# A change to a kernel

A Trainium2 kernel in Tile for eight cores. Each change is traced through the code before it is run; then its result is given, and at the end why.

## The inputs

From the reference program:

~~~python
D_MODEL = 2048
BATCH = 1
SEQ = 256
DEPTH = 2
D_CONV = D_MODEL // 2
CONV_WIDTH = 31
D_POOL = D_MODEL // 2
POOL_WINDOWS = (2, 4, 8, 16)
POOL_GROUP = D_POOL // len(POOL_WINDOWS)
D_SHORT = D_MODEL
SHORT_WIDTH = 3
D_FF = -(-8 * D_MODEL // (3 * 256)) * 256
N_EVEN = (DEPTH + 1) // 2
N_ODD = DEPTH // 2
EPS = 1e-6
kernel_name = 'hybrid_conformer_pool_shortconv_block'
_drawn_inputs = setup_float32
def setup_float32(seed: int = 0) -> dict:
    key = jax.random.key(0)
    ks = jax.random.split(key, 20)
    d = D_MODEL
    x = jax.random.normal(ks[0], (BATCH, SEQ, d), jnp.float32)
    mix_norm_e = 1.0 + 0.02 * jax.random.normal(ks[1], (N_EVEN, d), jnp.float32)
    w_in_e = _normal(ks[2], (N_EVEN, d, 2 * D_CONV + D_POOL), d)
    conv_w_e = _normal(ks[3], (N_EVEN, CONV_WIDTH, D_CONV), CONV_WIDTH)
    conv_b_e = 0.02 * jax.random.normal(ks[4], (N_EVEN, D_CONV), jnp.float32)
    ln_g_e = 1.0 + 0.02 * jax.random.normal(ks[5], (N_EVEN, D_CONV), jnp.float32)
    ln_b_e = 0.02 * jax.random.normal(ks[6], (N_EVEN, D_CONV), jnp.float32)
    w_pool_e = _normal(ks[7], (N_EVEN, len(POOL_WINDOWS), POOL_GROUP, POOL_GROUP), POOL_GROUP)
    pool_scale_e = 1.0 + 0.02 * jax.random.normal(ks[8], (N_EVEN, D_POOL), jnp.float32)
    w_out_e = _normal(ks[9], (N_EVEN, D_CONV + D_POOL, d), D_CONV + D_POOL)
    mix_norm_o = 1.0 + 0.02 * jax.random.normal(ks[10], (N_ODD, d), jnp.float32)
    w_in_o = _normal(ks[11], (N_ODD, d, 3 * D_SHORT), d)
    conv_w_o = _normal(ks[12], (N_ODD, SHORT_WIDTH, D_SHORT), SHORT_WIDTH)
    w_out_o = _normal(ks[13], (N_ODD, D_SHORT, d), D_SHORT)
    ffn_norm = 1.0 + 0.02 * jax.random.normal(ks[14], (DEPTH, d), jnp.float32)
    w_gate = _normal(ks[15], (DEPTH, d, D_FF), d)
    w_up = _normal(ks[16], (DEPTH, d, D_FF), d)
    w_down = _normal(ks[17], (DEPTH, D_FF, d), D_FF)
    final_norm = 1.0 + 0.02 * jax.random.normal(ks[18], (d,), jnp.float32)
    return {'x': x, 'mix_norm_e': mix_norm_e, 'w_in_e': w_in_e, 'conv_w_e': conv_w_e,
            'conv_b_e': conv_b_e, 'ln_g_e': ln_g_e, 'ln_b_e': ln_b_e, 'w_pool_e': w_pool_e,
            'pool_scale_e': pool_scale_e, 'w_out_e': w_out_e, 'mix_norm_o': mix_norm_o,
            'w_in_o': w_in_o, 'conv_w_o': conv_w_o, 'w_out_o': w_out_o, 'ffn_norm': ffn_norm,
            'w_gate': w_gate, 'w_up': w_up, 'w_down': w_down, 'final_norm': final_norm}
def setup_float32(seed=0):
    import zlib
    import numpy as np
    out = dict(_drawn_inputs(seed))
    spreads = {}
    factors = {'mix_norm_e': 2.921,
     'ln_g_e': 19.951,
     'ln_b_e': 21.259,
     'pool_scale_e': 4.055,
     'mix_norm_o': 2.696,
     'ffn_norm': 2.831,
     'final_norm': 8.082,
     'conv_b_e': 4.981}
    for name, (base, spread) in spreads.items():
        noise = np.random.default_rng([zlib.crc32(name.encode()), seed]).standard_normal(out[name].shape)
        drawn = base * np.exp(spread * noise) if base else spread * noise
        out[name] = __import__('jax').numpy.asarray(drawn.astype(out[name].dtype))
    for name, factor in factors.items():
        out[name] = (out[name] * factor).astype(out[name].dtype)
    return out
def setup_inputs():
    return {k: jnp.asarray(v).astype(jnp.bfloat16) for k, v in setup_float32(0).items()}
~~~

## The kernel

This version passes the check below.

~~~python
import numpy as np
import concourse.bass as bass
from concourse import mybir
BF = mybir.dt.bfloat16
F32 = mybir.dt.float32
ALU = mybir.AluOpType
ACT = mybir.ActivationFunctionType
S8 = ("core_a", "core_b", "hbm")
T = 128
EPS = 1e-6
def input_shard_spec():
    return {
        "conv_w_e": (None, None, S8),
        "conv_b_e": (None, S8),
        "ln_g_e": (None, S8),
        "ln_b_e": (None, S8),
        "w_pool_e": (None, ("core_a", "core_b"), None, "hbm"),
        "pool_scale_e": (None, S8),
        "w_out_e": (None, None, S8),
        "mix_norm_o": (None, S8),
        "conv_w_o": (None, None, S8),
        "w_out_o": (None, None, S8),
        "ffn_norm": (None, S8),
        "w_gate": (None, None, S8),
        "w_up": (None, None, S8),
        "w_down": (None, None, S8),
        "final_norm": (S8,),
    }
def _bands():
    t = np.arange(256)
    out = np.zeros((8, 128, 2, 256), np.float32)
    for r in range(8):
        w = (2, 4, 8, 16)[r // 2]
        cnt = np.minimum(t + 1, w).astype(np.float32)
        src, dst = t[:, None], t[None, :]
        b = ((src <= dst) & (src > dst - w)) / cnt[None, :] - (src == dst)
        out[r] = b.reshape(2, 128, 256).transpose(1, 0, 2)
    return out
def kernel(tc, ins, outs):
    nc = tc.nc
    out = outs[0]
    import ml_dtypes
    bands = nc.inline_tensor(_bands().astype(ml_dtypes.bfloat16), name="pool_bands")
    ident_d = nc.inline_tensor(np.eye(128).astype(ml_dtypes.bfloat16), name="ident_bf")
    pid = nc.sync.partition_id()
    pe_pid = nc.tensor.partition_id()
    I32 = mybir.dt.int32
    def rsqrt(pool, y, x, shape):
        t = pool.tile(shape, F32, name=f"rsq{shape[1]}")
        nc.vector.tensor_scalar(y.bitcast(I32), x.bitcast(I32), -0.5, float(0x5F376908), op0=ALU.mult, op1=ALU.add)
        for c in (1.5008789, 1.5000006):
            nc.vector.scalar_tensor_tensor(t[:], y, -0.5, y, op0=ALU.mult, op1=ALU.mult)
            nc.vector.tensor_tensor(t[:], t[:], x, op=ALU.mult)
            nc.vector.scalar_tensor_tensor(y, t[:], c, y, op0=ALU.add, op1=ALU.mult)
    loads = []
    window = [1 << 20]
    def wload(o, i, after=None):
        ins_ = nc.sync.dma_start(out=o, in_=i)
        if after is not None:
            tc.add_manual_dep(
                ins_.ins,
                after.ins.name,
                mybir.DependencyInfo(mybir.DependencyClass.Sync, mybir.DependencyReason.DATA),
                reason="hold weight loads behind an exchange",
            )
        size = 2 * int(np.prod(o.shape))
        ahead = size
        for prev, psize in reversed(loads):
            ahead += psize
            if ahead > window[0] + psize:
                tc.add_manual_dep(
                    ins_.ins,
                    prev.ins.name,
                    mybir.DependencyInfo(mybir.DependencyClass.Sync, mybir.DependencyReason.DATA),
                    reason="pace weight loads",
                )
                break
        loads.append((ins_, size))
        return ins_
    with (
        tc.sbuf_pool(name="keep", bufs=1) as keep,
        tc.sbuf_pool(name="tmp", bufs=2) as tmp,
        tc.psum_pool(name="psA", bufs=4) as psA,
        tc.psum_pool(name="psB", bufs=2) as psB,
        tc.psum_pool(name="psC", bufs=2) as psC,
    ):
        ident = keep.tile([128, 128], BF, name="ident")
        identf = keep.tile([128, 128], F32, name="identf")
        ones = keep.tile([128, 128], BF, name="ones")
        ones8s = keep.tile([8, 128], F32, name="ones8s")
        epst = keep.tile([128, 1], F32, name="epst")
        spinw = keep.tile([128, 128], BF, name="spinw")
        warm = keep.tile([128, 1], F32, name="warm")
        vec1 = keep.tile([128, 16], F32, name="vec1")
        vrow1 = keep.tile([16, 128], BF, name="vrow1")
        veca = keep.tile([128, 31], F32, name="veca")
        vrowa = keep.tile([31, 128], BF, name="vrowa")
        NV = 16
        vrow = keep.tile([NV, 128], BF, name="vrow")
        vec = keep.tile([128, NV], F32, name="vec")
        gfin = keep.tile([128, 256], BF, name="gfin")
        h = [keep.tile([128, 2, T], F32, name=f"h{s}") for s in range(2)]
        hg = [keep.tile([128, 2, T], F32, name=f"hg{s}") for s in range(2)]
        htok = [hg[s][:].rearrange("p j t -> p (j t)") for s in range(2)]
        statr = [keep.tile([8, 2 * T], F32, name=f"statr{s}") for s in range(2)]
        pr = [keep.tile([128, 8, T], BF, name=f"pr{s}") for s in range(2)]
        ar = [keep.tile([128, 8, T], BF, name=f"ar{s}") for s in range(2)]
        hr = [[keep.tile([128, 8, 2 * T], BF, name=f"hr0_{s}") for s in range(2)],
              [keep.tile([128, 8, 2 * T + 2], BF, name=f"hr1_{s}") for s in range(2)]]
        hr.append(hr[0])
        sr = [[keep.tile([128, 2 * T], BF, name=f"sr{l}_{s}") for s in range(2)] for l in range(3)]
        fsr = [keep.tile([128, 8, 2], F32, name=f"fsr{s}") for s in range(2)]
        g0r = [keep.tile([128, 8, 3 * T], BF, name=f"g0r{s}") for s in range(2)]
        g1r = [keep.tile([128, 8, 2 * T], BF, name=f"g1r{s}") for s in range(2)]
        ghr = [keep.tile([128, 4, T], BF, name=f"ghr{s}") for s in range(2)]
        yr = [[pr[s], ar[s]] for s in range(2)]
        fr = hr[1]
        shared = [*statr, *pr, *ar, *hr[0], *hr[1], *sr[0], *sr[1], *sr[2], *g0r, *g1r, *ghr, *fsr]
        gu0 = keep.tile([128, 16, 2, 384], BF, name="gu0")
        gu1 = keep.tile([128, 16, 2, 320], BF, name="gu1")
        wd = keep.tile([128, 8, 5, 256], BF, name="wd")
        wdh = keep.tile([128, 4, 256], BF, name="wdh")
        wo_e = keep.tile([128, 16, 256], BF, name="wo_e")
        sem_at = [0]
        NSEM = 30
        with tc.collective(
            replica_groups=[list(range(8))], shared_outs=[t[:] for t in shared], sems=NSEM
        ) as cc, tc.manual_schedule(engines={mybir.EngineType.PE, mybir.EngineType.Pool, mybir.EngineType.DVE, mybir.EngineType.Activation}):
            held = {}
            def bcast(dst, src, pattern, hold=None, flush=True, **kw):
                key = hold if hold is not None else "one"
                if key not in held:
                    held[key] = [cc.sems[sem_at[0]], 0, []]
                    sem_at[0] += 1
                g = held[key]
                g[1] += cc.remote_dma_broadcast_einops(dst, src, remote_sem=g[0], repeat=pattern, **kw)
                g[2].append(dst)
                if flush:
                    cc.wait_inc(g[0], g[1], acquire=g[2])
                    del held[key]
            with tc.sbuf_pool(name="early", bufs=1) as early:
                xt = [early.tile([128, 2048], BF, name=f"xt{s}") for s in range(2)]
                xT = [early.tile([128, 16, T], BF, name=f"xT{s}") for s in range(2)]
                diag = early.tile([128, 31, 128], BF, name="diag")
                wv = early.tile([128, 16, 128], BF, name="wv")
                wg = early.tile([128, 16, 128], BF, name="wg")
                wb = early.tile([128, 16, 256], BF, name="wb")
                wp = early.tile([128, 2, 128], BF, name="wp")
                band = early.tile([128, 2, 256], BF, name="band")
                aext = early.tile([128, 30 + 256], BF, name="aext")
                bt = [early.tile([128, 256], BF, name=f"bt{s}") for s in range(2)]
                x2 = ins["x"][0]
                win = ins["w_in_e"][0]
                def winsec(base):
                    return win[:, bass.ds(pid * 128 + base, 128)].rearrange("(k p) c -> p k c", p=128)
                sc, gp = nc.scalar, nc.gpsimd
                for q in range(2):
                    wload(xt[0][:, 1024 * q:1024 * q + 1024], x2[0:128, 1024 * q:1024 * q + 1024])
                sc.dma_start(out=ident[:], in_=ident_d[:])
                sc.dma_start(out=vrow1[:], in_=ins["mix_norm_e"][0].rearrange("(a b) -> a b", b=128))
                sc.dma_start(out=vrowa[:], in_=ins["conv_w_e"][0])
                nc.vector.memset(spinw[:], 0.0)
                nc.vector.memset(epst[:], EPS)
                nc.vector.memset(warm[:], 0.0)
                sc.activation(warm[:], warm[:], ACT.Sigmoid)
                gp.dma_start(out=vrow[0:1, :], in_=ins["conv_b_e"][:])
                gp.dma_start(out=vrow[1:2, :], in_=ins["ln_g_e"][:])
                gp.dma_start(out=vrow[2:3, :], in_=ins["ln_b_e"][:])
                gp.dma_start(out=vrow[3:4, :], in_=ins["pool_scale_e"][:])
                gp.dma_start(out=vrow[4:8, :], in_=ins["ffn_norm"].rearrange("l (a b) -> (l a) b", b=128))
                gp.dma_start(out=vrow[8:10, :], in_=ins["mix_norm_o"][0].rearrange("(a b) -> a b", b=128))
                gp.dma_start(out=vrow[10:16, :], in_=ins["conv_w_o"][0].rearrange("k (a b) -> (k a) b", b=128))
                wload(wg[:], winsec(1024))
                wload(wv[:], winsec(0))
                wload(xt[1][:], x2[128:256, :])
                wb_d = win[:, bass.ds((pid // 2) * 256 + 2048, 256)].rearrange("(k p) c -> p k c", p=128)
                for k0 in (0, 8):
                    wload(wb[:, k0:k0 + 8, :], wb_d[:, k0:k0 + 8, :])
                wload(band[:], bands[bass.ds(pid, 1)].rearrange("o p s t -> (o p) s t"))
                wload(wp[:], ins["w_pool_e"][0, 0].rearrange("(i p) c -> p i c", p=128))
                window[0] = 704 << 10
                woe = ins["w_out_e"][0].rearrange("(k p) c -> p k c", p=128)
                for k0 in (8, 12, 0, 4):
                    wload(wo_e[:, k0:k0 + 4, :], woe[:, k0:k0 + 4, :])
                KS = [*range(0, 16, 2), *range(1, 16, 2)]
                CHUNKS = ((0, 4), (4, 8), (8, 11), (11, 14), (14, 16))
                def kslice(k0, k1):
                    return slice(KS[k0], KS[k1 - 1] + 1, 2)
                def pieces(chunks):
                    return [(k, min(k + 2, k1)) for k0, k1 in chunks for k in range(k0, k1, 2)]
                def load_g0(l, chunks=CHUNKS, after=None):
                    g_ = ins["w_gate"][l].rearrange("(k p) c -> p k c", p=128)
                    u_ = ins["w_up"][l].rearrange("(k p) c -> p k c", p=128)
                    for k0, k1 in pieces(chunks):
                        ks = kslice(k0, k1)
                        wload(gu0[:, ks, 0, :], g_[:, ks, 0:384], after)
                        wload(gu0[:, ks, 1, :], u_[:, ks, 0:384], after)
                def load_g1(l, chunks, after=None):
                    g_ = ins["w_gate"][l].rearrange("(k p) c -> p k c", p=128)
                    u_ = ins["w_up"][l].rearrange("(k p) c -> p k c", p=128)
                    for k0, k1 in pieces(chunks):
                        ks = kslice(k0, k1)
                        wload(gu1[:, ks, 0, :], g_[:, ks, 384:704], after)
                        wload(gu1[:, ks, 1, :], u_[:, ks, 384:704], after)
                def load_d(l, after=None):
                    d_ = ins["w_down"][l]
                    for r in range(8):
                        for t0, t1 in ((0, 3), (3, 5)):
                            wload(wd[:, r, t0:t1, :], d_[704 * r + 128 * t0:704 * r + 128 * t1, :].rearrange("(t p) c -> p t c", p=128), after)
                    dh = d_.rearrange("(r q) c -> r q c", q=704)[:, 640:704, :]
                    for a in range(4):
                        wload(wdh[:, a, :], dh[:, 16 * a:16 * a + 16, :], after)
                window[0] = 1 << 20
                load_g0(0, CHUNKS[:1])
                window[0] = 704 << 10
                load_g0(0, CHUNKS[1:])
                load_g1(0, CHUNKS)
                window[0] = 1 << 20
                load_d(0)
                window[0] = 704 << 10
                nc.gpsimd.memset(ones[:], 1.0)
                nc.gpsimd.memset(ones8s[:], 1.0 / 1024)
                nc.gpsimd.memset(aext[:, 0:30], 0.0)
                for l in range(3):
                    for s in range(2):
                        nc.gpsimd.memset(sr[l][s][:], 0.0)
                wps = psC.tile([128, 128], F32, name="wps", tag="C")
                def spin(n):
                    for _ in range(n):
                        nc.tensor.matmul(wps[:], spinw[:], spinw[:], start=True, stop=True)
                spin(28)
                dg = [None, None]
                ssqs = [None, None]
                def xsq(s):
                    junk = xT[s][:].rearrange("p k t -> p (k t)")
                    ssq = ssqs[s] = tmp.tile([128, 2], F32, name="ssq")
                    nc.vector.scalar_tensor_tensor(junk[:, 0:1024], xt[s][:, 0:1024], 1.0, xt[s][:, 0:1024], op0=ALU.mult, op1=ALU.mult, accum_out=ssq[:, 0:1])
                    nc.scalar.activation(junk[:, 1024:2048], xt[s][:, 1024:2048], ACT.Square, accum_out=ssq[:, 1:2])
                def xrstd(s):
                    rst = tmp.tile([128, 1], F32, name="rst")
                    nc.vector.tensor_tensor(rst[:], ssqs[s][:, 0:1], ssqs[s][:, 1:2], op=ALU.add)
                    nc.vector.tensor_scalar(rst[:], rst[:], 1.0 / 2048, EPS, op0=ALU.mult, op1=ALU.add)
                    rsq = tmp.tile([128, 1], F32, name="rsq")
                    rsqrt(tmp, rsq[:], rst[:], [128, 1])
                    dg[s] = tmp.tile([128, 128], BF, name="dg")
                    nc.vector.tensor_scalar(dg[s][:], ident[:], rsq[:, 0:1], None, op0=ALU.mult)
                def xtrans(s, banks, on_dve):
                    for k4 in banks:
                        px = psA.tile([128, 4, T], F32, name="px", tag="A")
                        for i in range(4):
                            k = 4 * k4 + i
                            nc.tensor.matmul(px[:, i, :], xt[s][:, 128 * k:128 * k + 128], dg[s][:], start=True, stop=True)
                        if k4 in on_dve:
                            g4 = vec1[:, 4 * k4:4 * k4 + 4].unsqueeze(2).to_broadcast([128, 4, T])
                            nc.vector.tensor_tensor(xT[s][:, 4 * k4:4 * k4 + 4, :], px[:], g4, op=ALU.mult)
                        else:
                            for i in range(4):
                                k = 4 * k4 + i
                                nc.scalar.mul(xT[s][:, k, :], px[:, i, :], vec1[:, k:k + 1])
                def diags(ks, eng):
                    for k in ks:
                        if eng is nc.scalar:
                            eng.mul(diag[:, k, :], ident[:], veca[:, k:k + 1])
                        else:
                            eng.tensor_scalar(diag[:, k, :], ident[:], veca[:, k:k + 1], None, op0=ALU.mult)
                def xown():
                    pxo = psC.tile([128, 2, 2, T], BF, name="pxo", tag="C")
                    for s in range(2):
                        for j in range(2):
                            nc.tensor.transpose(pxo[:, s, j, :], xt[s][:, bass.ds(pe_pid * 256 + 128 * j, 128)], ident[:])
                    for s in range(2):
                        nc.scalar.copy(h[s][:], pxo[:, s])
                def xgain():
                    for s in range(2):
                        for j in range(2):
                            nc.vector.tensor_scalar(hg[s][:, j, :], h[s][:, j, :], gv[:, j:j + 1], None, op0=ALU.mult)
                def gate(s, mid=None):
                    pg = psB.tile([128, T], F32, name="pg", tag="B")
                    for k in range(16):
                        if k == 8 and mid is not None:
                            mid()
                        nc.tensor.matmul(pg[:], wg[:, k, :], xT[s][:, k, :], start=k == 0, stop=k == 15)
                    sg = tmp.tile([128, T], F32, name="sg")
                    nc.scalar.activation(sg[:], pg[:], ACT.Sigmoid)
                    return sg
                def val(s):
                    pv = psB.tile([128, T], F32, name="pv", tag="B")
                    for k in range(16):
                        nc.tensor.matmul(pv[:], wv[:, k, :], xT[s][:, k, :], start=k == 0, stop=k == 15)
                    return pv
                def glu(s, pv, sg):
                    nc.vector.tensor_tensor(aext[:, 30 + T * s:30 + T * s + T], pv[:], sg[:], op=ALU.mult)
                ac = [early.tile([128, T], F32, name=f"ac{s}") for s in range(2)]
                st = [early.tile([128, 2 * T], BF, name=f"st{s}") for s in range(2)]
                lnv = [{} for s in range(2)]
                def conv(s):
                    pc = psC.tile([128, T], F32, name="pc", tag="C")
                    for k in range(31):
                        nc.tensor.matmul(pc[:], diag[:, k, :], aext[:, T * s + k:T * s + k + T], start=k == 0, stop=k == 30)
                    nc.scalar.activation(st[s][:, 0:T], pc[:], ACT.Identity, bias=vec[:, 0:1])
                    nc.scalar.activation(st[s][:, T:2 * T], pc[:], ACT.Square, bias=vec[:, 0:1])
                    nc.vector.tensor_scalar(ac[s][:], pc[:], vec[:, 0:1], None, op0=ALU.add)
                def stats(s):
                    pst = psC.tile([128, 2 * T], F32, name="pst", tag="C")
                    for i in range(2):
                        nc.tensor.matmul(pst[:, T * i:T * i + T], ones[:], st[s][:, T * i:T * i + T], start=True, stop=True)
                    srow = tmp.tile([1, 2 * T], F32, name="srow")
                    nc.scalar.copy(srow[:], pst[0:1, :])
                    bcast(statr[s][:], srow[:], "R p f -> S (R p) f")
                def b_proj(s, mid=None):
                    pb = psB.tile([128, 256], F32, name="pb", tag="B")
                    for k in range(16):
                        if k == 8 and mid is not None:
                            mid()
                        nc.tensor.matmul(pb[:], xT[s][:, k, :], wb[:, k, :], start=k == 0, stop=k == 15)
                    nc.scalar.copy(bt[s][:], pb[:])
                def pool_a(s):
                    pp = psB.tile([128, 2, T], F32, name="pp", tag="B")
                    for i in range(2):
                        for s2 in range(s + 1):
                            nc.tensor.matmul(pp[:, i, :], bt[s2][:, 128 * i:128 * i + 128], band[:, s2, T * s:T * s + T], start=s2 == 0, stop=s2 == s)
                    pl = tmp.tile([128, 2, T], BF, name="pl")
                    nc.scalar.copy(pl[:], pp[:])
                    return pl
                def pool_b(s, pl):
                    pq = psB.tile([128, T], F32, name="pq", tag="B")
                    for i in range(2):
                        nc.tensor.matmul(pq[:], wp[:, i, :], pl[:, i, :], start=i == 0, stop=i == 1)
                    po = tmp.tile([128, T], BF, name="po")
                    nc.scalar.mul(po[:], pq[:], vec[:, 3:4])
                    bcast(pr[s][:], po[:], "R p f -> S p R f")
                def ln_m(s):
                    ps = psC.tile([128, 2 * T], F32, name="pls", tag="C")
                    nc.tensor.matmul(ps[:], ones8s[:], statr[s][:], start=True, stop=True)
                    return ps
                def ln_a(s, ps, m2=None):
                    if m2 is None:
                        m2 = tmp.tile([128, T], F32, name="m2")
                        nc.scalar.activation(m2[:], ps[:, 0:T], ACT.Square)
                    xc = tmp.tile([128, T], F32, name="xc")
                    nc.vector.tensor_tensor(xc[:], ac[s][:], ps[:, 0:T], op=ALU.subtract)
                    va = tmp.tile([128, T], F32, name="va")
                    nc.vector.tensor_tensor(va[:], ps[:, T:2 * T], m2[:], op=ALU.subtract)
                    nc.vector.tensor_scalar(va[:], va[:], 0.0, EPS, op0=ALU.max, op1=ALU.add)
                    sd = tmp.tile([128, T], F32, name="sd")
                    rsqrt(tmp, sd[:], va[:], [128, T])
                    return xc, sd
                def ln_b(s, xc, sd, mid=None):
                    nc.vector.tensor_tensor(xc[:], xc[:], sd[:], op=ALU.mult)
                    sg = tmp.tile([128, T], F32, name="sg2")
                    nc.scalar.activation(sg[:], xc[:], ACT.Sigmoid, scale=vec[:, 1:2], bias=vec[:, 2:3])
                    y = tmp.tile([128, T], F32, name="y")
                    nc.vector.tensor_scalar(y[:], xc[:], vec[:, 1:2], vec[:, 2:3], op0=ALU.mult, op1=ALU.add)
                    if mid is not None:
                        mid()
                    ao = tmp.tile([128, T], BF, name="ao")
                    nc.vector.tensor_tensor(ao[:], y[:], sg[:], op=ALU.mult)
                    bcast(ar[s][:], ao[:], "R p f -> S p R f")
                xsq(0)
                vps1 = psC.tile([128, 16], BF, name="vps1", tag="C")
                nc.tensor.transpose(vps1[:], vrow1[:], ident[0:16, 0:16])
                nc.scalar.copy(vec1[:], vps1[:])
                vpsa = psC.tile([128, 31], BF, name="vpsa", tag="C")
                nc.tensor.transpose(vpsa[:], vrowa[:], ident[0:31, 0:31])
                nc.scalar.copy(veca[:], vpsa[:])
                spin(14)
                xrstd(0)
                diags(range(0, 31, 3), nc.gpsimd)
                diags(range(1, 31, 3), nc.scalar)
                xtrans(0, range(4), (0, 2, 3))
                diags((2, 11, 20, 29), nc.scalar)
                diags((5, 8, 14, 17, 23, 26), nc.vector)
                sg0 = gate(0)
                pv0 = val(0)
                glu(0, pv0, sg0)
                vps = psC.tile([128, NV], BF, name="vps", tag="C")
                nc.tensor.transpose(vps[:], vrow[:], ident[0:NV, 0:NV])
                xsq(1)
                nc.vector.tensor_copy(vec[:], vps[:])
                sq2048 = float(np.sqrt(2048.0))
                gv = keep.tile([128, 6], F32, name="gv")
                xrstd(1)
                conv(0)
                nc.vector.tensor_scalar(gv[:], vec[:, 4:10], sq2048, None, op0=ALU.mult)
                stats(0)
                xtrans(1, (0, 1, 2), (0, 1))
                lnst = []
                def pls0():
                    ps = ln_m(0)
                    m2 = tmp.tile([128, T], F32, name="m2")
                    nc.scalar.activation(m2[:], ps[:, 0:T], ACT.Square)
                    xtrans(1, (3,), ())
                    lnst.extend(ln_a(0, ps, m2))
                b_proj(0, pls0)
                pl0 = pool_a(0)
                sg1 = gate(1, lambda: pool_b(0, pl0))
                pv1 = val(1)
                ln_b(0, *lnst)
                glu(1, pv1, sg1)
                xown()
                conv(1)
                xgain()
                nc.gpsimd.tensor_copy(identf[:], ident[:])
                GC = (0, 4, 2)
                sent = [None]
                def resid(s, po, l, split=False, mid=None):
                    hb = tmp.tile([128, 2, T], BF, name="hb")
                    for j in range(2):
                        p_ = po[j][:] if split else po[:, j, :]
                        sent[0] = nc.vector.scalar_tensor_tensor(hb[:, j, :], p_, gv[:, GC[l] + j:GC[l] + j + 1], hg[s][:, j, :], op0=ALU.mult, op1=ALU.add)
                        if split:
                            bcast(hr[l][s][:, :, T * j:T * j + T], hb[:, j, :], "R p f -> S p R f", hold=None if s == 0 else "hb", flush=s == 0 or j == 1)
                    if mid is not None:
                        mid()
                    if split:
                        for j in range(2):
                            nc.vector.tensor_tensor(h[s][:, j, :], h[s][:, j, :], po[j][:], op=ALU.add)
                    else:
                        bcast(hr[l][s][:, :, 0:2 * T], hb[:].rearrange("p j t -> p (j t)"), "R p f -> S p R f")
                        nc.vector.tensor_tensor(h[s][:], h[s][:], po[:], op=ALU.add)
                    hq = tmp.tile([128, 2, T], BF, name="hq", tag="hq")
                    nc.scalar.activation(hq[:], h[s][:], ACT.Square)
                    def send():
                        pss = psC.tile([128, T], F32, name="pss", tag="C")
                        for j in range(2):
                            nc.tensor.matmul(pss[:], ones[:], hq[:, j, :], start=j == 0, stop=j == 1)
                        srow = tmp.tile([1, 2 * T], BF, name="srow2")
                        nc.vector.tensor_copy(srow[:, 0:T], pss[0:1, :])
                        nc.vector.tensor_tensor(srow[:, T:2 * T], pss[0:1, :], srow[:, 0:T], op=ALU.subtract)
                        bcast(sr[l][s][0:8, :], srow[:], "R p f -> S (R p) f")
                        if l < 2:
                            for j in range(2):
                                nc.vector.tensor_scalar(hg[s][:, j, :], h[s][:, j, :], gv[:, GC[l + 1] + j:GC[l + 1] + j + 1], None, op0=ALU.mult)
                    return send
                def rnorm(l, s):
                    pr_ = psC.tile([128, T], F32, name="prn", tag="C")
                    for i in range(2):
                        nc.tensor.matmul(pr_[:], ones[:], sr[l][s][:, T * i:T * i + T], start=i == 0, stop=i == 1)
                    R = tmp.tile([128, T], F32, name="R")
                    vs = tmp.tile([128, T], F32, name="vs")
                    nc.vector.tensor_scalar(vs[:], pr_[:], 2048 * EPS, None, op0=ALU.add)
                    rsqrt(tmp, R[:], vs[:], [128, T])
                    return R
                def hk(l, s, k):
                    return hr[l][s][:, k // 2, T * (k % 2):T * (k % 2) + T]
                def bc3(R, n):
                    return R[:].unsqueeze(1).to_broadcast([128, n, T])
                def gu_group0(l, s, mid):
                    pg = psA.tile([128, 3, T], F32, name="pg0", tag="A")
                    pu = psA.tile([128, 3, T], F32, name="pu0", tag="A")
                    for q, (k0, k1) in enumerate(CHUNKS):
                        for i, ps in enumerate((pg, pu)):
                            for m in range(3):
                                for k in KS[k0:k1]:
                                    nc.tensor.matmul(ps[:, m, :], gu0[:, k, i, 128 * m:128 * m + 128], hk(l, s, k), start=k == 0 and m == 0, stop=k == 15 and m == 2)
                        for f in mid.get(q, ()):
                            f()
                    R = Rs[s]
                    gr = tmp.tile([128, 3, T], BF, name="gr")
                    nc.vector.tensor_tensor(gr[:], pg[:], bc3(R, 3), op=ALU.mult)
                    nc.scalar.activation(gr[:], gr[:], ACT.Silu)
                    ur = tmp.tile([128, 3, T], BF, name="ur")
                    nc.vector.tensor_tensor(ur[:], pu[:], bc3(R, 3), op=ALU.mult)
                    nc.vector.tensor_tensor(ur[:], ur[:], gr[:], op=ALU.mult)
                    bcast(g0r[s][:], ur[:].rearrange("p m t -> p (m t)"), "R p f -> S p R f", hold=s, flush=False)
                def gu_group1(l, s, R, mid={}):
                    pg = psA.tile([128, 3, T], F32, name="pg1", tag="A")
                    pu = psA.tile([128, 2, T], F32, name="pu1", tag="A")
                    for q, (k0, k1) in enumerate(CHUNKS):
                        for i, ps in enumerate((pg, pu)):
                            for m in range(2):
                                for k in KS[k0:k1]:
                                    nc.tensor.matmul(ps[:, m, :], gu1[:, k, i, 128 * m:128 * m + 128], hk(l, s, k), start=k == 0 and m == 0, stop=i == 1 and k == 15 and m == 1)
                        for f in mid.get(q, ()):
                            f()
                    for k in range(16):
                        for i in range(2):
                            nc.tensor.matmul(pg[64 * i:64 * i + 64, 2, :], gu1[:, k, i, 256:320], hk(l, s, k), start=False, stop=k == 15)
                    ur = tmp.tile([128, 2, T], BF, name="ur1")
                    nc.vector.tensor_tensor(ur[:], pu[:], bc3(R, 2), op=ALU.mult)
                    gr = tmp.tile([128, 3, T], BF, name="gr1")
                    gh = tmp.tile([64, T], BF, name="gh")
                    uh = tmp.tile([64, T], BF, name="uh")
                    nc.vector.tensor_tensor(gr[:, 0:2, :], pg[:, 0:2, :], bc3(R, 2), op=ALU.mult)
                    nc.scalar.activation(gr[:, 0:2, :], gr[:, 0:2, :], ACT.Silu)
                    nc.vector.tensor_tensor(gh[:], pg[0:64, 2, :], R[0:64, :], op=ALU.mult)
                    nc.scalar.activation(gh[:], gh[:], ACT.Silu)
                    nc.vector.tensor_tensor(uh[:], pg[64:128, 2, :], R[64:128, :], op=ALU.mult)
                    nc.vector.tensor_tensor(ur[:], ur[:], gr[:, 0:2, :], op=ALU.mult)
                    bcast(g1r[s][:], ur[:].rearrange("p m t -> p (m t)"), "R p f -> S p R f", hold=s, flush=False)
                    nc.vector.tensor_tensor(uh[:], uh[:], gh[:], op=ALU.mult)
                    bcast(ghr[s][:], uh[:], "R (a b) f -> S (R b) a f", sizes={"a": 4, "b": 16}, hold=s, flush=True)
                def ktiles(s):
                    g0 = [[(wd[:, r, t, :], g0r[s][:, r, T * t:T * t + T]) for t in range(3)] for r in range(8)]
                    g1 = [[(wd[:, r, 3 + t, :], g1r[s][:, r, T * t:T * t + T]) for t in range(2)] for r in range(8)]
                    if s == 0:
                        ks = [x for r in range(8) for x in g0[r] + g1[r]]
                    else:
                        ks = sum(g0, []) + sum(g1, [])
                    return ks + [(wdh[:, a, :], ghr[s][:, a, :]) for a in range(4)]
                Rs = [None, None]
                def mkR(l, s):
                    def f():
                        Rs[s] = rnorm(l, s)
                    return f
                def ffn_up(l, mid):
                    gu_group0(l, 0, mid)
                    gu_group0(l, 1, {1: [mkR(l, 1)]})
                    gu_group1(l, 0, Rs[0])
                    gu_group1(l, 1, Rs[1])
                pos = [[psA.tile([128, T], F32, name="poe0", tag="A") for _ in range(2)], None]
                po1 = None
                def wout_e(s, part, mid=None):
                    nonlocal po1
                    if pos[s] is None:
                        po1 = psB.tile([128, 2, T], F32, name="poe1", tag="B")
                        pos[s] = [po1[:, 0, :], po1[:, 1, :]]
                    for j in range(2):
                        if j == 1 and mid is not None:
                            mid()
                        for k in range(8):
                            if part == 0:
                                nc.tensor.matmul(pos[s][j][:], wo_e[:, 8 + k, 128 * j:128 * j + 128], pr[s][:, k, :], start=k == 0 and (s == 0 or j == 0), stop=False)
                            else:
                                nc.tensor.matmul(pos[s][j][:], wo_e[:, k, 128 * j:128 * j + 128], ar[s][:, k, :], start=False, stop=k == 7 and (s == 0 or j == 1))
                wout_e(0, 0, lambda: stats(1))
                wout_e(0, 1)
                snd0 = resid(0, pos[0], 0, split=True)
                held_m = []
                def mid1():
                    held_m.append(ln_m(1))
                    m2 = tmp.tile([128, T], F32, name="m2")
                    nc.scalar.activation(m2[:], held_m[0][:, 0:T], ACT.Square)
                    held_m.append(m2)
                    snd0()
                b_proj(1, mid1)
                pl1 = pool_a(1)
                ln1 = ln_a(1, *held_m)
                def first():
                    pool_b(1, pl1)
                    ln_b(1, *ln1)
                    nc.scalar.activation(warm[:], warm[:], ACT.Silu)
                snd1 = []
                def last():
                    wout_e(1, 1)
                    snd1.append(resid(1, po1, 0))
                gu_group0(0, 0, {0: [first], 1: [mkR(0, 0)], 2: [lambda: wout_e(1, 0)], 4: [last]})
            with tc.sbuf_pool(name="late", bufs=1, reuse_waits="tile") as late:
                wi = late.tile([128, 16, 3, 256], BF, name="wi")
                wo_o = late.tile([128, 16, 256], BF, name="wo_o")
                win_o = ins["w_in_o"][0]
                for sec in (1, 2, 0):
                    v_ = win_o[:, bass.ds(pid * 256 + 2048 * sec, 256)].rearrange("(k p) c -> p k c", p=128)
                    for q in range(8):
                        ks = slice(2 * q, 2 * q + 2)
                        wload(wi[:, ks, sec, :], v_[:, ks, :])
                woo = ins["w_out_o"][0].rearrange("(k p) c -> p k c", p=128)
                for q in range(8):
                    wload(wo_o[:, 2 * q:2 * q + 2, :], woo[:, 2 * q:2 * q + 2, :])
                gu_group1(0, 0, Rs[0], {1: [lambda: snd1[0]()]})
                gu_group0(0, 1, {2: [mkR(0, 1)]})
                gu_group1(0, 1, Rs[1])
                load_g0(1)
                snd = None
                for s in range(2):
                    po = psB.tile([128, 2, T], F32, name="pod", tag="B")
                    ks = ktiles(s)
                    for j in range(2):
                        for i, (w_, a_) in enumerate(ks):
                            nc.tensor.matmul(po[:, j, :], w_[:, 128 * j:128 * j + 128], a_, start=i == 0, stop=i == len(ks) - 1)
                        if j == 0 and snd is not None:
                            snd()
                    snd = resid(s, po, 1)
                cv = late.tile([128, 2, 2 + 256], F32, name="cv")
                nc.vector.memset(cv[:, :, 0:2], 0.0)
                def sec(s, n, js, ps, at=0):
                    for j in js:
                        for k in range(16):
                            nc.tensor.matmul(ps[:, j - at, :], wi[:, k, n, 128 * j:128 * j + 128], hk(1, s, k), start=k == 0, stop=k == 15)
                def conv_a(s, pv_, cr):
                    o0 = 2 + T * s
                    cys = []
                    for j in range(2):
                        nc.vector.tensor_tensor(cv[:, j, o0:o0 + T], pv_[j][:, 0, :], cr[:, j, :], op=ALU.mult)
                        cy = tmp.tile([128, T], F32, name="cy")
                        nc.scalar.mul(cy[:], cv[:, j, o0 - 2:o0 - 2 + T], vec[:, 10 + j:11 + j])
                        cys.append(cy)
                    return cys
                def conv_b(s, cys, R):
                    o0 = 2 + T * s
                    for tap in (1, 2):
                        for j, cy in enumerate(cys):
                            w_ = vec[:, 10 + 2 * tap + j:11 + 2 * tap + j]
                            nc.vector.scalar_tensor_tensor(cy[:], cv[:, j, o0 - 2 + tap:o0 - 2 + tap + T], w_, cy[:], op0=ALU.mult, op1=ALU.add)
                    for cy in cys:
                        nc.vector.tensor_tensor(cy[:], cy[:], R[:], op=ALU.mult)
                def wout_o(s, mid=None):
                    po = [psB.tile([128, T], F32, name="poo", tag="B") for _ in range(2)]
                    for j in range(2):
                        for k in range(16):
                            nc.tensor.matmul(po[j][:], wo_o[:, k, 128 * j:128 * j + 128], yr[s][k % 2][:, k // 2, :], start=k == 0, stop=k == 15)
                    return resid(s, po, 2, split=True, mid=mid)
                snd_o = [None, None]
                for s in range(2):
                    pcc = psA.tile([128, 2, T], F32, name="pcc", tag="A")
                    pv_ = [psA.tile([128, 1, T], F32, name="pvv", tag="A") for _ in range(2)]
                    sec(s, 1, (0,), pcc)
                    R = rnorm(1, s)
                    sec(s, 1, (1,), pcc)
                    R2 = tmp.tile([128, T], F32, name="R2")
                    nc.vector.tensor_tensor(R2[:], R[:], R[:], op=ALU.mult)
                    cr = tmp.tile([128, 2, T], F32, name="cr", tag="cr")
                    nc.vector.tensor_tensor(cr[:], pcc[:], bc3(R2, 2), op=ALU.mult)
                    if s == 0:
                        snd()
                    for j in range(2):
                        sec(s, 2, (j,), pv_[j], j)
                    cy = conv_a(s, pv_, cr)
                    if s == 1:
                        snd_o[0] = wout_o(0, lambda: conv_b(s, cy, R))
                    else:
                        conv_b(s, cy, R)
                    pb_ = [psA.tile([128, 1, T], F32, name="pbb0", tag="A"), psA.tile([128, 1, T], F32, name="pbb1", tag="A")]
                    yb = tmp.tile([128, 2, T], BF, name="yb")
                    for j in range(2):
                        sec(s, 0, (j,), pb_[j], j)
                        nc.vector.tensor_tensor(yb[:, j, :], pb_[j][:, 0, :], cy[j][:], op=ALU.mult)
                        bcast(yr[s][j][:], yb[:, j, :], "R p f -> S p R f", hold="y", flush=j == 1)
                def totok(s):
                    pt = psC.tile([128, 256], F32, name="pt", tag="C")
                    for j in range(2):
                        nc.tensor.transpose(pt[:, 128 * j:128 * j + 128], h[s][:, j, :], identf[:])
                    nc.scalar.copy(htok[s], pt[:])
                totok(0)
                load_g1(1, CHUNKS)
                window[0] = 1 << 20
                load_d(1)
                nc.sync.dma_start(out=gfin[:], in_=ins["final_norm"][:].partition_broadcast(128))
                def wout_1():
                    snd_o[1] = wout_o(1)
                ffn_up(2, {0: [snd_o[0]], 1: [wout_1], 2: [mkR(2, 0)], 3: [lambda: (snd_o[1](), totok(1))]})
                nc.scalar.activation(warm[:], warm[:], ACT.Sqrt)
                def finish(s, engs):
                    tot = tmp.tile([128, 1], F32, name="tot")
                    nc.vector.reduce_sum(tot[:], fsr[s][:], axis=mybir.AxisListType.XY)
                    nc.scalar.activation(tot[:], tot[:], ACT.Sqrt, scale=1.0 / 2048, bias=epst[:, 0:1])
                    tr = tmp.tile([128, 1], F32, name="tr")
                    nc.vector.reciprocal(tr[:], tot[:])
                    for q in range(4):
                        rs = slice(2 * q, 2 * q + 2)
                        nc.vector.tensor_scalar(fr[s][:, rs, 0:256], fr[s][:, rs, 0:256], tr[:, 0:1], None, op0=ALU.mult)
                        engs[q % len(engs)].dma_start(
                            out=out[0, T * s:T * s + T, 512 * q:512 * q + 512].rearrange("p (r c) -> p r c", c=256),
                            in_=fr[s][:, rs, 0:256],
                        )
                for s in range(2):
                    ks = ktiles(s)
                    fs = tmp.tile([128, 2], F32, name="fs")
                    for c, cs in enumerate((slice(0, 128), slice(128, 256)) if s == 0 else (slice(0, 176), slice(176, 256))):
                        w = cs.stop - cs.start
                        pf = psB.tile([128, w], F32, name="pf", tag="B")
                        for i, (w_, a_) in enumerate(ks):
                            nc.tensor.matmul(pf[:], a_, w_[:, cs], start=i == 0, stop=i == len(ks) - 1)
                        if s == 1 and c == 0:
                            finish(0, [nc.sync])
                        fin = tmp.tile([128, w], F32, name="fin", tag="cr")
                        nc.vector.tensor_tensor(fin[:], pf[:], htok[s][:, cs], op=ALU.add)
                        fq = tmp.tile([128, w], BF, name="fq", tag="hq")
                        nc.scalar.activation(fq[:], fin[:], ACT.Square, accum_out=fs[:, c:c + 1])
                        pay = tmp.tile([128, w], BF, name="pay")
                        nc.vector.tensor_tensor(pay[:], fin[:], gfin[:, cs], op=ALU.mult)
                        if c == 1:
                            bcast(fsr[s][:], fs[:], "R p f -> S p R f")
                        bcast(fr[s][:, :, cs], pay[:], "R p f -> S p R f", hold=s, flush=c == 1)
                finish(1, [nc.sync, nc.scalar])
~~~

## The check

Each version is built for the chip and then run in the instruction-level simulator with its race detector on. The run must end, and the outputs must be finite and agree with the reference within bounds. A version can fail by a data race, a semaphore race, a deadlock, NaN or inf, wrong values, a read of memory that it has not written, or a refusal by the build. The simulator fills memory that was never written with NaN and refuses most reads of bytes that still belong to an earlier tile. Tile gives a tile its slot at its first write; tiles of one tag take their slots in the order in which the code first writes them, while other ready work may be reordered; a deadlock over slots is found when the kernel is built. The race detector takes semaphore waits and drains, with what follows from them, as order. Queue order serves between TensorE's matmuls and transposes, except in the row-tile case below; on another engine it does not order a compute instruction's write after an earlier compute instruction's read, whatever the distance. It also counts as data races, when nothing orders them, two engines on one PSUM bank and 32-partition quadrant, reads included; two matmuls from different row tiles of one tiling mode into one bank and quadrant; and two Pool instructions in which different Q7 cores both read or both write the same 16 partitions, the cores being counted from each operand's start partition. A wait on an engine's compute instruction covers its earlier compute instructions. Most reads of SBUF or PSUM bytes last written under another tensor's name are refused, padding included.

## Change 1, to the kernel above

~~~diff
--- before.py
+++ after.py
@@ -87,7 +87,7 @@
         ident = keep.tile([128, 128], BF, name="ident")
         identf = keep.tile([128, 128], F32, name="identf")
         ones = keep.tile([128, 128], BF, name="ones")
-        ones8s = keep.tile([8, 128], F32, name="ones8s")
+        ones8s = keep.tile([128, 128], BF, name="ones8s")
         epst = keep.tile([128, 1], F32, name="epst")
         spinw = keep.tile([128, 128], BF, name="spinw")
         warm = keep.tile([128, 1], F32, name="warm")
@@ -102,13 +102,13 @@
         h = [keep.tile([128, 2, T], F32, name=f"h{s}") for s in range(2)]
         hg = [keep.tile([128, 2, T], F32, name=f"hg{s}") for s in range(2)]
         htok = [hg[s][:].rearrange("p j t -> p (j t)") for s in range(2)]
-        statr = [keep.tile([8, 2 * T], F32, name=f"statr{s}") for s in range(2)]
+        statr = [keep.tile([128, 2 * T], BF, name=f"statr{s}") for s in range(2)]
         pr = [keep.tile([128, 8, T], BF, name=f"pr{s}") for s in range(2)]
         ar = [keep.tile([128, 8, T], BF, name=f"ar{s}") for s in range(2)]
         hr = [[keep.tile([128, 8, 2 * T], BF, name=f"hr0_{s}") for s in range(2)],
               [keep.tile([128, 8, 2 * T + 2], BF, name=f"hr1_{s}") for s in range(2)]]
         hr.append(hr[0])
-        sr = [[keep.tile([128, 2 * T], BF, name=f"sr{l}_{s}") for s in range(2)] for l in range(3)]
+        sr = [[keep.tile([128, T], BF, name=f"sr{l}_{s}") for s in range(2)] for l in range(3)]
         fsr = [keep.tile([128, 8, 2], F32, name=f"fsr{s}") for s in range(2)]
         g0r = [keep.tile([128, 8, 3 * T], BF, name=f"g0r{s}") for s in range(2)]
         g1r = [keep.tile([128, 8, 2 * T], BF, name=f"g1r{s}") for s in range(2)]
@@ -221,9 +221,8 @@
                 nc.gpsimd.memset(ones[:], 1.0)
                 nc.gpsimd.memset(ones8s[:], 1.0 / 1024)
                 nc.gpsimd.memset(aext[:, 0:30], 0.0)
-                for l in range(3):
-                    for s in range(2):
-                        nc.gpsimd.memset(sr[l][s][:], 0.0)
+                for t_ in (*statr, *sr[0], *sr[1], *sr[2]):
+                    nc.gpsimd.memset(t_[:], 0.0)
                 wps = psC.tile([128, 128], F32, name="wps", tag="C")
                 def spin(n):
                     for _ in range(n):
@@ -304,9 +303,10 @@
                     pst = psC.tile([128, 2 * T], F32, name="pst", tag="C")
                     for i in range(2):
                         nc.tensor.matmul(pst[:, T * i:T * i + T], ones[:], st[s][:, T * i:T * i + T], start=True, stop=True)
-                    srow = tmp.tile([1, 2 * T], F32, name="srow")
-                    nc.scalar.copy(srow[:], pst[0:1, :])
-                    bcast(statr[s][:], srow[:], "R p f -> S (R p) f")
+                    srow = tmp.tile([1, 2, 2 * T], BF, name="srow")
+                    nc.scalar.copy(srow[:, 0, :], pst[0:1, :])
+                    nc.vector.tensor_tensor(srow[:, 1, :], pst[0:1, :], srow[:, 0, :], op=ALU.subtract)
+                    bcast(statr[s][0:16, :], srow[:].rearrange("p i f -> p (i f)"), "R p (i f) -> S (i R p) f", sizes={"i": 2})
                 def b_proj(s, mid=None):
                     pb = psB.tile([128, 256], F32, name="pb", tag="B")
                     for k in range(16):
@@ -427,15 +427,14 @@
                         srow = tmp.tile([1, 2 * T], BF, name="srow2")
                         nc.vector.tensor_copy(srow[:, 0:T], pss[0:1, :])
                         nc.vector.tensor_tensor(srow[:, T:2 * T], pss[0:1, :], srow[:, 0:T], op=ALU.subtract)
-                        bcast(sr[l][s][0:8, :], srow[:], "R p f -> S (R p) f")
+                        bcast(sr[l][s][0:16, :], srow[:], "R p (i f) -> S (i R p) f", sizes={"i": 2})
                         if l < 2:
                             for j in range(2):
                                 nc.vector.tensor_scalar(hg[s][:, j, :], h[s][:, j, :], gv[:, GC[l + 1] + j:GC[l + 1] + j + 1], None, op0=ALU.mult)
                     return send
                 def rnorm(l, s):
                     pr_ = psC.tile([128, T], F32, name="prn", tag="C")
-                    for i in range(2):
-                        nc.tensor.matmul(pr_[:], ones[:], sr[l][s][:, T * i:T * i + T], start=i == 0, stop=i == 1)
+                    nc.tensor.matmul(pr_[:], ones[:], sr[l][s][:], start=True, stop=True)
                     R = tmp.tile([128, T], F32, name="R")
                     vs = tmp.tile([128, T], F32, name="vs")
                     nc.vector.tensor_scalar(vs[:], pr_[:], 2048 * EPS, None, op0=ALU.add)
@@ -534,17 +533,17 @@
                     held_m.append(m2)
                     snd0()
                 b_proj(1, mid1)
-                pl1 = pool_a(1)
                 ln1 = ln_a(1, *held_m)
                 def first():
-                    pool_b(1, pl1)
+                    pool_b(1, pl1[0])
                     ln_b(1, *ln1)
                     nc.scalar.activation(warm[:], warm[:], ACT.Silu)
                 snd1 = []
                 def last():
                     wout_e(1, 1)
                     snd1.append(resid(1, po1, 0))
-                gu_group0(0, 0, {0: [first], 1: [mkR(0, 0)], 2: [lambda: wout_e(1, 0)], 4: [last]})
+                pl1 = []
+                gu_group0(0, 0, {0: [lambda: pl1.append(pool_a(1))], 1: [first, mkR(0, 0)], 2: [lambda: wout_e(1, 0)], 4: [last]})
             with tc.sbuf_pool(name="late", bufs=1, reuse_waits="tile") as late:
                 wi = late.tile([128, 16, 3, 256], BF, name="wi")
                 wo_o = late.tile([128, 16, 256], BF, name="wo_o")
~~~

### Trace

1. Hunks in order.
 - `ones8s` goes from [8,128] F32 to [128,128] BF.
 - `statr[s]` goes from [8,256] F32 to [128,256] BF, and `sr[l][s]` from [128,256] to [128,128] BF. All of these are shared tiles.
 - The Pool memset loop now clears both `statr` tiles and the six `sr` tiles.
 - `stats` builds a [1,2,256] BF `srow` from an ACT copy and a DVE subtract, and broadcasts it into `statr[s][0:16, :]`.
 - `send` broadcasts the same [1,256] `srow2` into `sr[l][s][0:16, :]`.
 - `rnorm` issues one matmul instead of two.
 - `pool_a(1)` moves into slot 0 of `gu_group0(0, 0, ...)`, and `first` moves into slot 1 beside `mkR(0, 0)`.

2. Values of the weight and sums. 1/1024 is a power of two, so BF holds it exactly. In `ln_m`, `ones8s` [128 K, 128 M] times `statr[s]` [128 K, 256 N] gives 256 fp32 columns, 1 KiB of one PSUM bank. Both operands are now BF. Rows 0-7 carry the high parts, rows 8-15 the remainders, and rows 16-127 zeros. The sum over all rows is the sum of eight totals to about 16 bits. Is that enough for `va = ps[:, T:2T] - m2`? The relative error is near 2^-17 of the mean square, small beside the BF outputs unless the variance nearly vanishes, and the inputs do not suggest that. Values hold.

3. `srow` in `stats`. `nc.scalar.copy(srow[:, 0, :], pst[0:1, :])` writes 256 elements. `nc.vector.tensor_tensor(srow[:, 1, :], pst[0:1, :], srow[:, 0, :], op=ALU.subtract)` reads one PSUM and one SBUF input. The Trainium skill's PSUM page allows VectorE at most one PSUM tensor input, and here there is one. Could ACT and DVE meet on `pst`'s bank? DVE reads `srow[:, 0, :]`, which the ACT copy writes, so DVE starts after the copy has finished. Closed by that operand.

4. Broadcast shapes. For `stats`, the source is [1,512] with i=2, f=256; the destination is [16,256] = (2·8·1, 256). For `send`, the source is [1,256] with i=2, f=128; the destination is [16,128]. Sender R fills rows R and 8+R, which no other sender shares. The destination steps eight rows in `i`, the only partition dimension larger than one. How the helper orders its dimensions is not printed. The existing `"R (a b) f -> S (R b) a f"` already splits a partition dimension through the same helper, but the rewritten descriptor itself cannot be inspected.

5. `rnorm`. `ones` times `sr[l][s][:]` gives 128 columns with `start=True, stop=True`, one group. Rows 0-7 plus 8-15 equal the two former terms. Rows 16-127 were written by the memset under the same name. No unwritten byte is read.

6. The moved pooling work. `b_proj(1, mid1)` writes `bt[1]`. After chunk 0 of `gu_group0`, `pl1.append(pool_a(1))` runs; after chunk 1, `pool_b(1, pl1[0])` runs. The list is defined before the call, so the closure finds it. psB tag "B" has two slots, in order pb(1), pp, pq, poe1. pb is released by the copy into `bt[1]`, pp by the copy into `pl`, pq by `nc.scalar.mul`. `poe1` appears at slot 2, after pq. Does a slot cycle arise? Each release precedes the needing write by two allocations, and none waits on a later instruction. `pg0` and `pu0` remain in psA, untouched.

7. Readers of `pr[1]` and `ar[1]`. `wout_e(1, 0)` runs at slot 2, after `pool_b` at slot 1; `wout_e(1, 1)` runs in `last` at slot 4. Each broadcast flushes with `cc.wait_inc(g[0], g[1], acquire=g[2])` before these. `mkR(0, 0)` follows `first` and reads `sr[0][0]`, sent in `mid1` through `snd0()`. The number and order of `bcast` calls are unchanged, so the 30 semaphores are used as before, each with its own count.

8. The new memsets against remote writes. Is `nc.gpsimd.memset(t_[:], 0.0)` on core A ordered before core B's write into A's `statr[0]`? Before this change nobody on A wrote `statr` locally; only `sr` was cleared.

9. First, how `sr` is protected. A's `conv(0)` matmuls wait for `diags(range(0, 31, 3), nc.gpsimd)`, which Pool issues after the memsets, and a wait on an engine's compute instruction covers its earlier compute instructions. Thus A's memsets precede A's `stats(0)` send. Peers send into A's `sr` only in `snd0`, after `ln_a(0)` has used the `statr[0]` contribution that A sent. The chain runs from A's memset through A's send and B's wait to B's later send. `sr` is ordered.

10. `statr[1]` is covered in the same way: `stats(1)` runs inside `wout_e(0, 0, ...)`, whose matmuls read `pr[0]`, received from all ranks.

11. `statr[0]` has no such predecessor. In program order `stats(0)` is the first `bcast`; `pool_b(0, pl0)` comes later, inside `gate(1)`. B's chain to that send consists of B's own loads, its own matmuls, its own `srow`. It contains no wait on anything A does after A's memset. B then writes rows B and 8+B of A's `statr[0]`, bytes that A's Pool memset also writes. A's local dependence between its memset and its own broadcast orders A's engines only.

12. Could the opening of the collective supply the order? `tc.collective(... shared_outs=...)` is entered before the memsets. A readiness handshake at that point would tell peers that the slot is free, not that a later memset has finished. Where the ready signal really sits is not printed. If it waits for A's accesses up to the first broadcast, the gap closes; no printed line shows that.

13. The large time gap between the memset and `stats(0)` makes a wrong value unlikely, yet elapsed time is not order for the detector. A late memset would erase a received row and spoil the mean.

14. Weighing. Arithmetic, shapes, banks and the reordered pooling close. The fault met first is step 11: the memset of `statr[0]` on one core against the first remote write from another, with no printed wait between them. The doubt lies in the unseen handshake of step 12. The forecast is a data race on `statr[0]`, with moderate confidence.

Verdict before the run: it fails with a data race (chance of passing: 40 in 100).

### Result

The version failed with a data race.

~~~text
concourse.bass_interp.WorkerRaceCondition: Worker process crashed during simulation: 1 (exit code 1), 2 (exit code 1), 3 (exit code 1), 4 (exit code 1), 5 (exit code 1), 6 (exit code 1), 7 (exit code 1), 8 (exit code 1)
Worker 1 raised bass_rust.RaceCondition: Multi-core race on statr0_131: prior op issued by core 0, current op issued by core 2 (detected on core 0)
WRITE(statr0_131) without proper synchronization with prior op WRITE(statr0_131) which is core 0 Pool instruction #15, but this WRITE is only synchronized with core 0 Pool instructions through #4.
Prior Instruction I-267 :  PL Memset wait:S[DMAHOSTGEN0_88]>=16 out=[dt.bfloat16@statr0_131_set:[[256, 128], [1, 256]]] mode=Const constant=0  layer=timed_kernel
Current Instruction I-503 :  PL RemoteDMABroadcastHostgenTriggerAnt wait:S[monotonic_255]>=R[Pool_monotonic_255_cnt] out=[dt.bfloat16@statr0_131_set:[[256, 16], [1, 256]]] in=[dt.bfloat16@srow_500_set:[[512, 1], [1, 512]]] contiguous_bytes=512 remote_sem=101 remote_sem_name=collective_0_88 local_sem_update=SyncUpdate(sync_type='semaphore', id=152, ant_name='DMAHOSTGEN1_88', update_mode='sem-add-imm', update_value=16, update_reg=None) src_stride_d=0 src_stride_i=512 src_stride_j=0 dst_stride_s=262144 dst_stride_i=2097152 dst_stride_j=0 dim_i=2 dim_j=1 dst_shared=False cce=0 cce_dtype=0 replica_ [cut]
Prior Instruction Traceback:
File "kernel.py", line 225, in kernel
nc.gpsimd.memset(t_[:], 0.0)
Current Instruction Traceback:
File "kernel.py", line 385, in kernel
stats(0)
File "kernel.py", line 309, in stats
bcast(statr[s][0:16, :], srow[:].rearrange("p i f -> p (i f)"), "R p (i f) -> S (i R p) f", sizes={"i": 2})
~~~

## Trying a fix

Step 11 found it: `statr0_131` is `statr[0]`, Pool #15 is core 0's memset I-267, and I-503 is core 2's `stats(0)` broadcast, ordered only through #4. A repair drops the `statr` memset; `ln_m` then may read only rows 0-15, which the peers fill.

~~~diff
--- before.py
+++ after.py
@@ -222,5 +222,5 @@
                 nc.gpsimd.memset(ones8s[:], 1.0 / 1024)
                 nc.gpsimd.memset(aext[:, 0:30], 0.0)
-                for t_ in (*statr, *sr[0], *sr[1], *sr[2]):
+                for t_ in (*sr[0], *sr[1], *sr[2]):
                     nc.gpsimd.memset(t_[:], 0.0)
                 wps = psC.tile([128, 128], F32, name="wps", tag="C")
@@ -332,5 +332,5 @@
                 def ln_m(s):
                     ps = psC.tile([128, 2 * T], F32, name="pls", tag="C")
-                    nc.tensor.matmul(ps[:], ones8s[:], statr[s][:], start=True, stop=True)
+                    nc.tensor.matmul(ps[:], ones8s[0:16, :], statr[s][0:16, :], start=True, stop=True)
                     return ps
                 def ln_a(s, ps, m2=None):
~~~

No local write to `statr` remains, as in the kernel before the change. Eight senders fill rows 0-15, and the 16-row contraction reads exactly those, so no NaN enters. The `sr` memsets keep the order of step 9. The printed strides, 262144 and 2097152, place rows R and 8+R as intended. What remains is a fault hidden so far, in the moved pooling or in the rounding of the two BF parts; neither looks likely. Chance of passing: 88 in 100.

The patched version passed the check.

The run confirms that the race is gone and that the moved pooling, the single `rnorm` matmul and the two-part sums pass together; no run tested any of them alone, and the patched version was not run on a chip. The patch cures the fault and adds no wait. It gives up the 128-row contraction in `ln_m` only: rows 16-127 of `statr` and `ones8s` stay allocated unused. No other printed clear needs mending.

## Why change 1 failed

The rule comes from the message: a remote write must be ordered after the receiver's own earlier write of the same bytes. Here the `cc.wait_inc` of this first broadcast cannot supply that order, since it makes the receiver's later accesses of `statr[0]` wait for the count. In the passing kernel no core wrote `statr` locally; eight senders filled all its eight rows.

On a chip the memset sits early on Pool, while a peer's `stats(0)` must first load, transpose, project and convolve, so harm is unlikely (not run) and only the checker objects.

The trace in hindsight. The forecast was right, and step 11 decided it. Step 9 has one false clause: "Peers send into A's `sr` only in `snd0`". `snd0` sends `sr[0][0]` alone; `snd1`, `snd` and `snd_o` send the other five, all later, so its conclusion stands, and the patched version still clears `sr`.

The guess in step 12 is settled: whatever order the peer has behind core 0's Pool stops short of the memset. Step 4's doubt about the unseen helper is settled too: the stride for `i` is eight times the stride of one row, as the trace counted. The 30 semaphores recount to 30.

To carry over. When a change adds a local write, such as a clear, of a buffer that other cores push into, check that an earlier exchange, or another wait, orders each peer's next push of those bytes after that write; in this kernel nothing orders the first broadcast after the memset of `statr[0]`.
